# Where the last FFN's post-norm gain is applied to the final split accumulator block (tail accumulation and output store)

A Trainium2 kernel in Tile, reviewed for correctness before it was run.

## The reference

~~~python
import math
import jax, jax.numpy as jnp
from jax import lax
import numpy as np
D_MODEL = 2048
BATCH = 1
SEQ = 256
DEPTH = 2
CHUNK = 64
Q_BLOCK = 128
N_MIXERS = 2
N_ATTN = (DEPTH + 1) // 2
N_RWKV = DEPTH // 2
DA_HEADS = 8
DA_HEAD_DIM = D_MODEL // DA_HEADS // 2
DA_V_DIM = 2 * DA_HEAD_DIM
ROT_DIM = DA_HEAD_DIM // 4
ROPE_THETA = 500000.0
DA_SUBLN_EPS = 1e-5
RW_HEAD = 64
RW_HEADS = D_MODEL // RW_HEAD
LORA_DECAY = 96
LORA_A = 96
LORA_GATE = 256
GN_EPS = 64e-5
FFN = 4 * D_MODEL
EPS = 1e-6
NEG_INF = -1e30
kernel_name = "hybrid_diffattn_rwkv7_sqrelu_stream"
def rms_norm(x, g, eps=EPS):
    xf = x.astype(jnp.float32)
    y = xf * lax.rsqrt(jnp.mean(xf * xf, axis=-1, keepdims=True) + eps)
    return (y * g.astype(jnp.float32)).astype(x.dtype)
def rope_partial(x, pos):
    half = ROT_DIM // 2
    inv_freq = ROPE_THETA ** (-jnp.arange(half, dtype=jnp.float32) * (2.0 / ROT_DIM))
    ang = pos[:, None] * inv_freq[None, :]
    cos = jnp.cos(ang)[None, :, None, :].astype(x.dtype)
    sin = jnp.sin(ang)[None, :, None, :].astype(x.dtype)
    x1 = x[..., :half]
    x2 = x[..., half:ROT_DIM]
    xp = x[..., ROT_DIM:]
    return jnp.concatenate([x1 * cos - x2 * sin, x2 * cos + x1 * sin, xp], axis=-1)
def diff_attention(h, wq, wk, wv, wo, lam_vecs, subln_g, lambda_init):
    B, S, _ = h.shape
    q = (h @ wq).reshape(B, S, 2 * DA_HEADS, DA_HEAD_DIM)
    k = (h @ wk).reshape(B, S, 2 * DA_HEADS, DA_HEAD_DIM)
    v = (h @ wv).reshape(B, S, DA_HEADS, DA_V_DIM)
    pos = jnp.arange(S, dtype=jnp.float32)
    q = rope_partial(q, pos) * (DA_HEAD_DIM ** -0.5)
    k = rope_partial(k, pos)
    lv = lam_vecs.astype(jnp.float32)
    lam = jnp.exp(jnp.sum(lv[0] * lv[1])) - jnp.exp(jnp.sum(lv[2] * lv[3])) + lambda_init
    outs = []
    for qb in range(S // Q_BLOCK):
        q0 = qb * Q_BLOCK
        k_end = q0 + Q_BLOCK
        s = jnp.einsum('bqhd,bkhd->bhqk', q[:, q0:k_end], k[:, :k_end]).astype(jnp.float32)
        q_chunk = (q0 + jnp.arange(Q_BLOCK)) // CHUNK
        k_chunk = jnp.arange(k_end) // CHUNK
        allowed = k_chunk[None, :] <= q_chunk[:, None]
        s = jnp.where(allowed[None, None], s, NEG_INF)
        p = jax.nn.softmax(s, axis=-1).reshape(B, DA_HEADS, 2, Q_BLOCK, k_end)
        pd = (p[:, :, 0] - lam * p[:, :, 1]).astype(v.dtype)
        outs.append(jnp.einsum('bhqk,bkhe->bqhe', pd, v[:, :k_end]))
    o = jnp.concatenate(outs, axis=1)
    o = rms_norm(o, subln_g, DA_SUBLN_EPS) * (1.0 - lambda_init)
    return o.reshape(B, S, DA_HEADS * DA_V_DIM) @ wo
def rwkv7_time_mix(h, mix, wr, wk, wv, wo, w0, w1, w2, a0, a1, a2, g1, g2,
                   k_k, k_a, r_k, lnx_g, lnx_b):
    B, S, D = h.shape
    f32 = jnp.float32
    xx = jnp.pad(h, ((0, 0), (1, 0), (0, 0)))[:, :-1] - h
    xr = h + xx * mix[0]
    xw = h + xx * mix[1]
    xk = h + xx * mix[2]
    xv = h + xx * mix[3]
    xa = h + xx * mix[4]
    xg = h + xx * mix[5]
    r = xr @ wr
    w = -jax.nn.softplus(-(w0 + jnp.tanh(xw @ w1) @ w2)) - 0.5
    k = xk @ wk
    v = xv @ wv
    a = jax.nn.sigmoid(a0 + (xa @ a1) @ a2)
    g = jax.nn.sigmoid(xg @ g1) @ g2
    def heads(t):
        return t.reshape(B, S, RW_HEADS, RW_HEAD).astype(f32)
    kk = heads(k * k_k)
    kk = kk / jnp.maximum(jnp.sqrt(jnp.sum(kk * kk, axis=-1, keepdims=True)), 1e-12)
    k = k * (1.0 + (a - 1.0) * k_a)
    r_h, k_h, v_h, a_h = heads(r), heads(k), heads(v), heads(a)
    decay = jnp.exp(-jnp.exp(heads(w)))
    def step(state, inp):
        rt, wt, kt, vt, kkt, at = inp
        sa = jnp.einsum('bhvk,bhk->bhv', state, -kkt)
        state = (state * wt[:, :, None, :]
                 + sa[..., None] * (kkt * at)[:, :, None, :]
                 + vt[..., None] * kt[:, :, None, :])
        yt = jnp.einsum('bhvk,bhk->bhv', state, rt)
        return state, yt
    xs = tuple(jnp.moveaxis(t, 1, 0) for t in (r_h, decay, k_h, v_h, kk, a_h))
    state0 = jnp.zeros((B, RW_HEADS, RW_HEAD, RW_HEAD), f32)
    _, y = lax.scan(step, state0, xs)
    y = jnp.moveaxis(y, 0, 1)
    mu = jnp.mean(y, axis=-1, keepdims=True)
    var = jnp.mean(jnp.square(y - mu), axis=-1, keepdims=True)
    y = ((y - mu) * lax.rsqrt(var + GN_EPS)).reshape(B, S, D)
    y = y * lnx_g.astype(f32) + lnx_b.astype(f32)
    bonus = jnp.sum(r_h * k_h * r_k.astype(f32), axis=-1, keepdims=True) * v_h
    out = (y + bonus.reshape(B, S, D)).astype(h.dtype) * g
    return out @ wo
def sqrelu_mlp(h, w1, w2):
    u = jax.nn.relu(h @ w1)
    return (u * u) @ w2
def setup_inputs(seed: int = 0) -> dict:
    key = jax.random.key(seed)
    ks = iter(jax.random.split(key, 48))
    f32 = jnp.float32
    def nrm(shape, scale):
        return jax.random.normal(next(ks), shape, f32) * scale
    def gain(shape):
        return 1.0 + 0.02 * jax.random.normal(next(ks), shape, f32)
    D = D_MODEL
    sd = D ** -0.5
    return {
        "x": nrm((BATCH, SEQ, D), 1.0),
        "g_pre_mix": gain((DEPTH, D)),
        "g_post_mix": gain((DEPTH, D)),
        "g_pre_ffn": gain((DEPTH, D)),
        "g_post_ffn": gain((DEPTH, D)),
        "ffn_w1": nrm((DEPTH, D, FFN), sd),
        "ffn_w2": nrm((DEPTH, FFN, D), FFN ** -0.5),
        "da_wq": nrm((N_ATTN, D, 2 * DA_HEADS * DA_HEAD_DIM), sd),
        "da_wk": nrm((N_ATTN, D, 2 * DA_HEADS * DA_HEAD_DIM), sd),
        "da_wv": nrm((N_ATTN, D, DA_HEADS * DA_V_DIM), sd),
        "da_wo": nrm((N_ATTN, DA_HEADS * DA_V_DIM, D), sd),
        "da_lambda": nrm((N_ATTN, 4, DA_HEAD_DIM), 0.1),
        "da_subln": gain((N_ATTN, DA_V_DIM)),
        "rw_mix": jax.random.uniform(next(ks), (N_RWKV, 6, D), f32),
        "rw_wr": nrm((N_RWKV, D, D), sd),
        "rw_wk": nrm((N_RWKV, D, D), sd),
        "rw_wv": nrm((N_RWKV, D, D), sd),
        "rw_wo": nrm((N_RWKV, D, D), sd),
        "rw_w0": jax.random.uniform(next(ks), (N_RWKV, D), f32, -6.0, -1.0),
        "rw_w1": nrm((N_RWKV, D, LORA_DECAY), sd),
        "rw_w2": nrm((N_RWKV, LORA_DECAY, D), 0.1 * LORA_DECAY ** -0.5),
        "rw_a0": nrm((N_RWKV, D), 0.1),
        "rw_a1": nrm((N_RWKV, D, LORA_A), sd),
        "rw_a2": nrm((N_RWKV, LORA_A, D), 0.1 * LORA_A ** -0.5),
        "rw_g1": nrm((N_RWKV, D, LORA_GATE), sd),
        "rw_g2": nrm((N_RWKV, LORA_GATE, D), LORA_GATE ** -0.5),
        "rw_kk": 0.85 + 0.05 * jax.random.normal(next(ks), (N_RWKV, D), f32),
        "rw_ka": gain((N_RWKV, D)),
        "rw_rk": nrm((N_RWKV, RW_HEADS, RW_HEAD), 0.1),
        "rw_lnx_g": gain((N_RWKV, D)),
        "rw_lnx_b": nrm((N_RWKV, D), 0.01),
    }
def reference(x, g_pre_mix, g_post_mix, g_pre_ffn, g_post_ffn, ffn_w1, ffn_w2,
              da_wq, da_wk, da_wv, da_wo, da_lambda, da_subln,
              rw_mix, rw_wr, rw_wk, rw_wv, rw_wo, rw_w0, rw_w1, rw_w2,
              rw_a0, rw_a1, rw_a2, rw_g1, rw_g2, rw_kk, rw_ka, rw_rk,
              rw_lnx_g, rw_lnx_b):
    for i in range(DEPTH):
        j = i // N_MIXERS
        hn = rms_norm(x, g_pre_mix[i])
        if i % N_MIXERS == 0:
            lambda_init = 0.8 - 0.6 * math.exp(-0.3 * i)
            m = diff_attention(hn, da_wq[j], da_wk[j], da_wv[j], da_wo[j],
                               da_lambda[j], da_subln[j], lambda_init)
        else:
            m = rwkv7_time_mix(hn, rw_mix[j], rw_wr[j], rw_wk[j], rw_wv[j], rw_wo[j],
                               rw_w0[j], rw_w1[j], rw_w2[j], rw_a0[j], rw_a1[j], rw_a2[j],
                               rw_g1[j], rw_g2[j], rw_kk[j], rw_ka[j], rw_rk[j],
                               rw_lnx_g[j], rw_lnx_b[j])
        x = x + rms_norm(m, g_post_mix[i])
        hn = rms_norm(x, g_pre_ffn[i])
        x = x + rms_norm(sqrelu_mlp(hn, ffn_w1[i], ffn_w2[i]), g_post_ffn[i])
    return x
_drawn_inputs = setup_inputs
def setup_inputs(seed=0):
    import zlib
    import numpy as np
    out = dict(_drawn_inputs(seed))
    spreads = {}
    factors = {'g_pre_ffn': 2.836,
     'g_post_ffn': 3.187,
     'da_subln': 8.956,
     'rw_w1': 8.0,
     'rw_w2': 8.0,
     'rw_lnx_g': 45.592,
     'rw_lnx_b': 64.0,
     'g_post_mix': 2.849,
     'rw_a0': 3.927,
     'rw_a1': 4.36,
     'rw_a2': 4.276,
     'rw_ka': 2.841,
     'rw_rk': 3.976}
    for name, (base, spread) in spreads.items():
        noise = np.random.default_rng([zlib.crc32(name.encode()), seed]).standard_normal(out[name].shape)
        drawn = base * np.exp(spread * noise) if base else spread * noise
        out[name] = __import__('jax').numpy.asarray(drawn.astype(out[name].dtype))
    for name, factor in factors.items():
        out[name] = (out[name] * factor).astype(out[name].dtype)
    return out
~~~

## The kernel before

This version passed the check below.

Parts that the change does not touch are left out, as marked.

~~~python
import math
from contextlib import ExitStack, contextmanager
import numpy as np
import concourse.bass as bass
import concourse.tile as tile
from concourse import mybir
from concourse._compat import with_exitstack
F32 = mybir.dt.float32
F32R = mybir.dt.float32r
I32 = mybir.dt.int32
AF = mybir.ActivationFunctionType
ALU = mybir.AluOpType
AX = mybir.AxisListType
PSUM = bass.MemoryType.PSUM
D = 2048
S = 256
P = 128
KT = D // P
FFN = 4 * D
EPS = 1e-6
SUBLN_EPS = 1e-5
GN_EPS = 64e-5
HD = 128
ROT = 32
RAW = 4
DECAY_C = math.exp(-0.5)
VECS = ["gm0", "gm1", "gf0", "gf1", "mix0", "mix1", "mix2", "mix3", "mix4", "mix5", "w0", "a0", "kk", "ka", "rk", "lng", "lnb"]
class Kern:
    def __init__(self, ctx, tc, a, upto):
# ... lines 30 to 32 left out
        self.cp = ctx.enter_context(tc.tile_pool(name="const", bufs=1))
        self.wp = ctx.enter_context(tc.tile_pool(name="wts", bufs=1))
        self.sm = ctx.enter_context(tc.tile_pool(name="small", bufs=1))
        top = ctx.enter_context(tc.tile_pool(name="top", bufs=1, side="right"))
        self.top = top.tile([P, 120], F32, name="top")
        self.pp = None
        vec = self.cp.tile([P, len(VECS), KT], F32, name="vec")
        nc.scalar.dma_start(vec, a["vec"])
        self.vec = {n: vec[:, i, :] for i, n in enumerate(VECS)}
        self.ident = self.cp.tile([P, P], F32, name="ident")
        nc.gpsimd.dma_start(self.ident, a["c_id"])
        self.ones = self.cp.tile([P, P], F32, name="ones")
        nc.gpsimd.memset(self.ones, 1.0)
        V_ = self.vec
        half = self.cp.tile([P, 5, KT], F32, name="halfv")
# ... lines 48 to 58 left out
    def banks(self, ctx, name, **roles):
        self.pp = ctx.enter_context(self.tc.tile_pool(name=name, bufs=1, space=PSUM))
        self.roles = roles
    def ps(self, role):
        return self.pp.tile([P, 512], F32, name="ps_" + role, tag=role, bufs=self.roles[role])
    def shifted(self, pool, name, o=448):
        t = pool.tile([P, 1024 + 128], F32R, name=name)
        return t[:, o // 4:o // 4 + 1024].rearrange("p (k t) -> p k t", k=4)
    def small(self, n, name):
        return self.sm.tile([P, n], F32, name=name, tag="sm", bufs=48)
# ... lines 69 to 83 left out
    def pair(self):
        return tuple(self.wp.tile([P, 1024], F32R, name="w" + y, tag="w" + y, bufs=4) for y in ("hi", "lo"))
    def parts(self, hi, lo, src, x, eng=None):
        self.nc.scalar.copy(hi[:, x], src[:, x])
        (eng or self.nc.vector).tensor_tensor(lo[:, x], src[:, x], hi[:, x].bitcast(F32), op=ALU.subtract)
    def raw(self, dram):
        out = []
        for x in range(0, dram.shape[-1], 1024):
            w = min(1024, dram.shape[-1] - x)
            raw = self.wp.tile([P, 1024], F32, name="raw", tag="raw", bufs=RAW)[:, :w]
# ... lines 94 to 125 left out
    def row(self, pool, dram, tag="row", bufs=1, width=D):
        r = pool.tile([P, width], F32, name=tag, tag=tag, bufs=bufs)
        self.nc.sync.dma_start(r, dram.partition_broadcast(P))
        return r
    def gains(self, pool, dram):
        def load(c, queue=self.nc.gpsimd):
            g = pool.tile([P, 512], F32, name="gpost", tag="gpost", bufs=2)
            queue.dma_start(g, dram[c * 512:c * 512 + 512].partition_broadcast(P))
            return g
        self.gain = {c: load(c, self.nc.sync) for c in range(2)}
        self.load_gain = load
    def beside(self, gen, delay=0):
# ... lines 138 to 174 left out
        return e
    def mm_b(self, ps, XH, XL, unit, kt0, first, last):
        for m in range(2):
            for half in range(2):
                e = self.mm_bh(ps, XH, XL, unit[half], kt0 // 4 + half, m, first and half == 0, last and half == 1)
                self.tick()
        return e
    def kick(self):
        if not self.due:
            return []
        self.due = False
        with self.behind(self.done):
            return [self.nc.tensor.matmul(self.ps("d")[:, :8], lhsT=self.ident, rhs=self.ident[:, :8], start=True, stop=True)]
    def mm_bh(self, ps, XH, XL, half, c, m, first, last, ks=range(4)):
        nc = self.nc
        wh, wl = (w.rearrange("p (k c) -> p k c", k=4) for w in half)
        cl = slice(m * P, (m + 1) * P)
        for k in ks:
            xh, xl = XH[c][:, k, :], XL[c][:, k, :]
            with self.behind(*self.kick()):
                nc.tensor.matmul(ps[m], lhsT=wh[:, k, cl], rhs=xh, start=first and k == 0, stop=False)
            nc.tensor.matmul(ps[m], lhsT=wh[:, k, cl], rhs=xl, start=False, stop=False)
            e = nc.tensor.matmul(ps[m], lhsT=wl[:, k, cl], rhs=xh, start=False, stop=last and k == 3)
        return e
    def proj_b(self, w, XH, XL, evac, panels=range(8), roles=("mm",), kicks=()):
        for pn in panels:
            self.due = pn in kicks
            ps = [self.ps(roles[pn % len(roles)])[:, :S] for _ in range(2)]
            for u in range(2):
                self.done = self.mm_b(ps, XH, XL, self.unit(w[pn, u]), 8 * u, u == 0, u == 1)
            for m in range(2):
                evac(pn * 2 + m, ps[m])
    def open_x(self, ctx, name, side):
        self.xp = ctx.enter_context(self.tc.tile_pool(name=name, bufs=1, side=side))
        return [self.xp.tile([P, 2, 512], F32, name=f"{name}{c}") for c in range(4)]
    def open_acc(self, ctx, name):
        ap = ctx.enter_context(self.tc.tile_pool(name=name, bufs=1, side="right"))
        self.acc = [ap.tile([P, 2, 512], F32, name=f"{name}{c}") for c in range(4)]
    def square(self, src, ss, scale=1.0):
        junk = self.xp.tile([P, 512], F32, name="junk", tag="junk")[:, :src.shape[-1]]
        return self.nc.scalar.activation(junk, src, AF.Square, scale=scale, accum_out=ss)
    def rms(self, src, t):
        ss = self.small(4, "ss")
        for c in range(4):
            self.sqi = self.square(src[c][:, t, :], ss[:, c:c + 1])
        return self.rms_scale(ss, 1, D, EPS, "pre", 4)
    def spread(self, rs, tmp, role, bufs=1):
        nc = self.nc
        pb = self.ps(role)[:, :S]
        for t in range(2):
            nc.tensor.transpose(pb[:, t * P:(t + 1) * P], rs[t].to_broadcast([P, P]), self.ident)
        return pb
    def gained(self, hi, lo, src, g):
        return (self.nc.scalar.activation(hi, src, AF.Copy, scale=g),
                self.nc.vector.scalar_tensor_tensor(lo, src, g, hi.bitcast(F32), op0=ALU.mult, op1=ALU.subtract))
    @contextmanager
    def behind(self, *ins):
        with ExitStack() as ctx:
            for i in ins:
                ctx.enter_context(self.tc.issue_after(i.ins))
            yield
    def acc_add(self, c, ps, first):
        nc, acc = self.nc, self.acc[c]
        for t in range(2):
            if first:
                nc.scalar.copy(acc[:, t, :], ps[t])
            else:
                nc.vector.tensor_tensor(acc[:, t, :], ps[t], acc[:, t, :], op=ALU.add)
    def acc_last(self, c, ps, xs=None, tmp=None):
        for t in range(2):
            self.acc_tail(c, t, slice(0, 512), ps[t], xs, tmp)
    def acc_tail(self, c, t, x, ps, xs, tmp):
        nc, at = self.nc, self.acc[c][:, t, x]
        if (c, t) == (0, 0):
            self.pss = [self.small(5, "pss") for _ in range(2)]
            self.mom = [[self.small(5, "mom") for _ in range(3)] for _ in range(2)]
            self.got = [0, 0]
            self.tails = [None, None]
        n = self.got[t]
        self.got[t] += 1
        if xs:
            xx, xa, aa = (m[:, n:n + 1] for m in self.mom[t])
            xt = xs[c][:, t, x]
            self.square(xt, xx, D ** -0.5)
        nc.vector.tensor_tensor(at, ps[:, x], at, op=ALU.add)
        self.square(at, self.pss[t][:, n:n + 1])
        if xs or x.start == 0:
            nc.vector.tensor_tensor(at, at, self.gain[c][:, x], op=ALU.mult)
        if t and x.stop == 512 and c < 2:
            self.gain[c + 2] = self.load_gain(c + 2)
        if xs:
            junk = tmp.tile([P, 512], F32, name="junkv", tag="junkv", bufs=1)[:, x]
            e = nc.vector.scalar_tensor_tensor(junk, xt, 2.0 / D, at, op0=ALU.mult, op1=ALU.mult, accum_out=xa)
            self.tails[t] = e, self.square(at, aa, D ** -0.5)
    def rms_ahead(self, t):
        nc, r, n = self.nc, self.post[t], self.got[t]
        xx, xa, aa = (self.small(1, "mom1") for _ in range(3))
        for dst, src in zip((xx, xa, aa), self.mom[t]):
            nc.vector.tensor_reduce(dst, src[:, :n], axis=AX.X, op=ALU.add)
        nc.vector.tensor_scalar_add(xx, xx, EPS)
        v = self.small(1, "pre_v")
        nc.vector.tensor_scalar(v, aa, r, xa, op0=ALU.mult, op1=ALU.add)
        nc.vector.tensor_scalar(v, v, r, xx, op0=ALU.mult, op1=ALU.add)
        nc.vector.tensor_scalar_max(v, v, EPS)
        return self.rsqrt(v, 1, "pre")
    def postnorm(self, xs, after=None, ahead=False):
        nc, acc = self.nc, self.acc
        rs, self.post, self.next = [], [], []
        for t in range(2):
            rs.append(self.rms_scale(self.pss[t][:, :self.got[t]], 1, D, EPS, "post", 4))
            self.post.append(rs[t])
            if ahead:
                with self.behind(self.tails[t][0]):
                    self.next.append(self.rms_ahead(t))
        dg = []
        def part(ps, n, src, right, first, last):
            for t in range(2):
                for k in range(2):
                    x = slice((2 * (n % 2) + k) * P, (2 * (n % 2) + k + 1) * P)
                    nc.tensor.matmul(ps[:, k, t * P:(t + 1) * P], lhsT=src[n // 2][:, t, x], rhs=right[t],
                                     start=first and t + k == 0, stop=last and t + k == 2)
        def turn(n, role):
            ps = self.ps(role).rearrange("p (k t) -> p k t", k=2)
            part(ps, n, xs, [self.ident] * 2, True, False)
            def finish():
                if not dg:
                    for t in range(2):
                        dg.append(self.xp.tile([P, P], F32, name=f"dgp{t}"))
                        self.dgi = nc.vector.tensor_scalar_mul(dg[t], self.ident, rs[t])
                part(ps, n, acc, dg, False, True)
                return ps
            return finish
        def diagonals(t, room):
            both = self.small(1, "both")
            nc.vector.tensor_tensor(both, rs[t], self.next[t], op=ALU.mult)
            dg.append(self.xp.tile([P, P], F32, name=f"dgp{t}"))
            dg.append(room)
            for d, sc in zip(dg[-2:], (self.next[t], both)):
                self.dgi = nc.vector.tensor_scalar_mul(d, self.ident, sc)
        def scaled(ps, n, t):
            for k in range(2):
                x = slice((2 * (n % 2) + k) * P, (2 * (n % 2) + k + 1) * P)
                for y, src in enumerate((xs, acc)):
                    nc.tensor.matmul(ps[:, k, t * P:(t + 1) * P], lhsT=src[n // 2][:, t, x], rhs=dg[2 * t + y],
                                     start=t + k + y == 0, stop=t + k + y == 3)
        def turned(n, role):
            ps = self.ps(role).rearrange("p (k t) -> p k t", k=2)
            for t in range(2):
                for k in range(2):
                    x = slice((2 * (n % 2) + k) * P, (2 * (n % 2) + k + 1) * P)
                    nc.tensor.transpose(ps[:, k, t * P:(t + 1) * P], xs[n // 2][:, t, x], self.ident)
            return ps
        def update(c, t, aside=False):
            if aside:
                nc.scalar.activation(acc[c][:, t, :], acc[c][:, t, :], AF.Copy, scale=rs[t])
                return nc.gpsimd.tensor_tensor(xs[c][:, t, :], acc[c][:, t, :], xs[c][:, t, :], op=ALU.add)
            return nc.vector.scalar_tensor_tensor(xs[c][:, t, :], acc[c][:, t, :], rs[t], xs[c][:, t, :],
                                                  op0=ALU.mult, op1=ALU.add)
        return turn, turned, update, after, (diagonals, scaled)
    def attention(self, xs):
        nc, a, tc = self.nc, self.a, self.tc
        with ExitStack() as ctx:
            ac = ctx.enter_context(tc.tile_pool(name="at_c", bufs=1))
            vp = ctx.enter_context(tc.tile_pool(name="at_v", bufs=1))
            tmp = ctx.enter_context(tc.tile_pool(name="at_t", bufs=2))
            xhl = ctx.enter_context(tc.tile_pool(name="at_x", bufs=1))
            qkv = ctx.enter_context(tc.tile_pool(name="at_q", bufs=10))
            XH, XL = [], []
            xt = [vp.tile([P, 4, S], F32, name="xt", tag="v", bufs=4) for _ in range(4)]
            pb = self.ps("mm")
            ps0 = [pb[:, S * m:S * m + S] for m in range(2)]
            loads = []
            for c in range(4):
                XH.append(self.shifted(xhl, f"xh{c}"))
                XL.append(self.shifted(xhl, f"xl{c}"))
                raw = self.wp.tile([P, 1024], F32, name="raw", tag="raw", bufs=RAW)
# ... lines 351 to 364 left out
            cst = ac.tile([P, 768], F32, name="cst")
            amask, rc, rsn = cst[:, 0:256], cst[:ROT, 256:512], cst[:ROT, 512:768]
            RB = ac.tile([P, S], F32, name="rb")
# ... lines 368 to 374 left out
            def swapped(t):
                sw = tmp.tile([ROT, 4, S], F32, name="sw", tag="sw", bufs=1)
# ... lines 377 to 384 left out
            QK = [[qkv.tile([P, 4, S], F32, name=f"{n}{c}", tag="qk") for n in "qk"] for c in range(4)]
            Q, K = ([x[i] for x in QK] for i in range(2))
# ... lines 387 to 410 left out
            pr = ac.tile([P, 2, 128], F32, name="pr")
# ... lines 412 to 421 left out
            V, OH, OL = [], [], []
            for c in range(4):
# ... lines 424 to 426 left out
                v = vp.tile([P, 2, 512], F32, name="v", tag="v", bufs=4)
# ... lines 428 to 432 left out
                OH.append(qkv.tile([P, 4, S], F32R, name="oh", tag="qk"))
                OL.append(qkv.tile([P, 4, S], F32R, name="ol", tag="qk"))
# ... lines 435 to 437 left out
            self.gains(ctx.enter_context(tc.tile_pool(name="at_g", bufs=1, side="right")), a["gpost"][0])
# ... lines 439 to 447 left out
    def attn_pair(self, j, qb, Q, K, V, OH, OL, amask, rq, nlam, gsub, tmp):
# ... lines 449 to 455 left out
        s = tmp.tile([P, 2, S], F32, name="s", tag="s")[:, :, :ke]
# ... lines 457 to 467 left out
        pd = tmp.tile([P, S], F32, name="pd", tag="pd")[:, :ke]
# ... lines 469 to 474 left out
        pdT = tmp.tile([P, S], F32, name="pdT", tag="pdT")[:, :ke]
# ... lines 476 to 482 left out
        junk = tmp.tile([P, 256], F32, name="junk2", tag="pd2")
# ... lines 484 to 486 left out
        on = tmp.tile([P, 256], F32, name="on", tag="on")
# ... lines 488 to 497 left out
    def ffn(self, i, xs, fin, store=None):
        nc, a, tc = self.nc, self.a, self.tc
        w1, w2 = a["ffn1"][i], a["ffn2"][i]
        with ExitStack() as ctx:
            pool = ctx.enter_context(tc.tile_pool(name=f"ff{i}", bufs=8))
            tmp = ctx.enter_context(tc.tile_pool(name=f"ff{i}_t", bufs=2))
            xhl = ctx.enter_context(tc.tile_pool(name=f"ff{i}_x", bufs=1))
            XH, XL = ([self.shifted(xhl, f"fx{y}{c}") for c in range(4)] for y in "hl")
# ... lines 506 to 535 left out
            RB = xhl.tile([P, S], F32, name="frb")
# ... lines 537 to 539 left out
            if after:
                after()
                self.open_acc(ctx, f"acc{i}")
            for fb in range(4):
                UH, UL = [], []
                def evac(m, ps):
                    m = m % 16
                    if m % 4 == 0:
                        UH.append(pool.tile([P, 4, S], F32R, name="uh", tag="pan"))
                        UL.append(pool.tile([P, 4, S], F32R, name="ul", tag="pan"))
                    r = tmp.tile([P, S], F32, name="r", tag="r", bufs=3)
# ... lines 551 to 559 left out
                if fb == 3:
                    self.gains(ctx.enter_context(tc.tile_pool(name=f"ff{i}_g", bufs=1, side="right")), a["gpostf"][i])
# ... lines 562 to 593 left out
    def rwkv(self, xs, fin, xctx, pctx):
        nc, a, tc = self.nc, self.a, self.tc
        outer = ExitStack()
        pool = outer.enter_context(tc.tile_pool(name="rw", bufs=1))
        self.tri = pool.tile([P, P], F32, name="tri")
        nc.gpsimd.dma_start(self.tri, a["c_rw"][:, 0:P])
        V_ = self.vec
        self.HG = tuple(pool.tile([P, 2, S], F32R, name=f"hg{y}") for y in "hl")
        self.PL = [pool.tile([P, 4, 4], F32, name=f"PL{g}") for g in range(4)]
        self.bon = [pool.tile([P, 2, 8], F32, name=f"bon{g}") for g in range(4)]
        dr = outer.enter_context(tc.tile_pool(name="rwd", bufs=1, space=bass.MemoryType.DRAM))
        xd = [dr.tile([P, 2, 512], F32, name=f"xd{c}") for c in range(4)]
        self.kbd = [dr.tile([P, 4, 4, 64], F32, name=f"kbd{c}") for c in range(8)]
        self.ard = [dr.tile([P, 8, 2, 64], F32, name=f"ard{c}") for c in range(8)]
        self.md = [dr.tile([P, 32, 32], F32, name=f"md{i}") for i in range(2)]
        self.ttd = [dr.tile([P, 32, 32], F32, name=f"ttd{i}") for i in range(2)]
        self.tnd = [dr.tile([64, 32, 32], F32, name=f"tnd{i}") for i in range(2)]
# ... lines 611 to 614 left out
        with ExitStack() as kc:
            rp = kc.enter_context(tc.tile_pool(name="rr", bufs=1))
            cst = rp.tile([P, 880], F32, name="rcst")
# ... lines 618 to 621 left out
            self.HW, self.HA = (tuple(rp.tile([P, 1, S], F32R, name=f"h{x}{y}") for y in "hl") for x in "wa")
            R = [rp.tile([P, 4, S], F32, name=f"r{c}") for c in range(4)]
            mix = kc.enter_context(tc.tile_pool(name="rmix", bufs=8))
            with ExitStack() as ctx:
                lt = ctx.enter_context(tc.tile_pool(name="rp_l", bufs=2))
                xp = ctx.enter_context(tc.tile_pool(name="rp_x", bufs=1))
                pj = ctx.enter_context(tc.tile_pool(name="rp", bufs=1))
                XX = [xp.tile([P, 4, S], F32, name=f"xx{c}") for c in range(4)]
                HN = [pj.tile([P, 4, S + 1], F32, name=f"hnT{c}") for c in range(4)]
                tmp = ctx.enter_context(tc.tile_pool(name="rp_t", bufs=6))
# ... lines 632 to 636 left out
                def mixed(i, c):
                    m = tmp.tile([P, 4, S], F32, name="m", tag="m")
# ... lines 639 to 642 left out
                def pair(mp, tag):
                    return tuple([mp.tile([P, 4, S], F32R, name=f"m{y}", tag=tag, bufs=8) for _ in range(4)] for y in "hl")
                def mixed_split(i, mp, tag, eng=nc.vector):
                    MH, ML = pair(mp, tag)
# ... lines 647 to 649 left out
                def lora(i, w, n, hid):
                    M = [mixed(i, c) for c in range(4)]
# ... lines 652 to 659 left out
                    for m in range(n):
                        t = lt.tile([P, S], F32, name="t", tag="t")
# ... lines 662 to 667 left out
                MH, ML = pair(mix, "mix")
# ... lines 669 to 678 left out
                dgr = lt.tile([P, S], F32, name="dgr", tag="t")
# ... lines 680 to 696 left out
                for c in range(4):
                    m = tmp.tile([P, 4, S], F32, name="m", tag="m")
# ... lines 699 to 752 left out
                xvp = vctx.enter_context(tc.tile_pool(name="rxv", bufs=1, side="right"))
# ... lines 754 to 756 left out
                VH, VL = mixed_split(3, xvp, "xv")
# ... lines 758 to 762 left out
                MH, ML = mixed_split(2, mix, "mix")
            inv = vctx.enter_context(tc.tile_pool(name="rinv", bufs=1, side="right"))
            tmp = kc.enter_context(tc.tile_pool(name="rk_t", bufs=1))
            kcur = [None]
            def ev_k(m, ps):
                g, q = m // 4, (m // 2) % 2
                if m % 2 == 0:
                    kcur[0] = tmp.tile([P, 2, S], F32, name="kr", tag="kr")
# ... lines 771 to 773 left out
            v0 = inv.tile([P, 2, 512], F32, name="v0")
# ... lines 775 to 782 left out
            def load(pn):
                l2 = self.raw(a["l2"][pn // 2, 0][:, 512 * (pn % 2):512 * (pn % 2) + 512])[0]
                un[pn] += [tmp.tile([P, 512], F32R, name=f"l2{y}", tag=f"l2{y}") for y in "hl"]
# ... lines 786 to 809 left out
            V = []
# ... lines 811 to 813 left out
        ld = outer.enter_context(tc.tile_pool(name="rs_l", bufs=1))
        sp = outer.enter_context(tc.tile_pool(name="rs", bufs=1))
        self.mid = None
        pre, OH, OL = {}, {}, {}
        G = {}
        def pres():
            for g in range(4):
                yield from self.after(lambda: g < 1 or ("kbt", g - 1) in done)
                yield from self.after(lambda: g < 2 or ("chain", g - 2) in done)
                pre[g] = yield from self.scan_pre(g, ld, sp)
                done.add(("pre", g))
        def emit(g, t, o):
            if g not in OH:
                OH[g] = self.mid.tile([P, 4, S], F32R, name="roh", tag="oT", bufs=6)
                OL[g] = self.mid.tile([P, 4, S], F32R, name="rol", tag="oT", bufs=6)
# ... lines 829 to 831 left out
        def norm(g, t, *args):
            if t == 0:
                G[g] = []
                def gate():
                    yield from self.after(lambda: g == 0 or ("norm", g - 1, 1) in done)
                    yield from self.gate(g, sp, G[g])
                    done.add(("gate", g))
# ... lines 839 to 843 left out
            else:
                yield from self.after(lambda: g < 3 or ("wo", g - 3) in done)
                emit(g, t, o)
            done.add(("norm", g, t))
# ... lines 848 to 856 left out
        for c in range(1, 4):
            vpanel(c)(sp.tile([P, 2, 512], F32, name="v", tag="v", bufs=3))
        self.wait(lambda: ("inv", 1) in done and ("norm", 0, 1) in done)
        vctx.close()
        self.mid = mid = mctx.enter_context(tc.tile_pool(name="rm", bufs=1, side="right"))
        self.acc = [mid.tile([P, 2, 512], F32, name=f"racc{c}") for c in range(4)]
        for h in held:
            emit(*h)
        def wo(g):
            self.wait(lambda: ("out", g, 0) in done and ("out", g, 1) in done)
            for c in range(4):
                ps = [self.ps("a" if g < 2 or c % 2 else "mm") for _ in range(2)]
                X = [{g: x[g]} for x in (OH, OL)]
                self.mm_a(ps, *X, self.unit(a["rwo"][g, c]), 4 * g, True, True)
# ... lines 871 to 884 left out
        def after():
            mctx.close()
            self.acc = None
        return xs, lambda: self.postnorm(xs, after)
    def decays(self, g, q, tmp, rq, un):
        nc, V_ = self.nc, self.vec
        self.op = {}
        def T2(name, bufs=1):
            self.op[name] = tmp.tile([P, 2, S], F32, name=name, tag=name, bufs=bufs)
# ... lines 894 to 916 left out
        ar = self.op["ar"] = tmp.tile([P, 8, 2, 64], F32, name="ar", tag="AR", bufs=2)
# ... lines 918 to 924 left out
    def scan_operands(self, g, q, tmp, rq, kq):
        nc, V_ = self.nc, self.vec
        def T2(name, bufs=1):
            return tmp.tile([P, 2, S], F32, name=name, tag=name, bufs=bufs)
# ... lines 929 to 936 left out
        kb = tmp.tile([P, 4, 4, 64], F32, name="kb", tag="KB", bufs=2)
# ... lines 938 to 959 left out
        rnx = tmp.tile([P, 512], F32, name="rnx", tag="rnx")
# ... lines 961 to 984 left out
        ms = tmp.tile([P, 8, 64], F32, name="ms", tag="ms")
# ... lines 986 to 992 left out
    def inverse_blocks(self, part, sp):
        nc = self.nc
        eng, queue = [(nc.vector, nc.scalar), (nc.gpsimd, nc.gpsimd)][part]
        MT = sp.tile([P, 32, 32], F32, name="MT", tag="MT")
        queue.dma_start(MT, self.md[part])
        TN = sp.tile([P, 32, 32], F32, name="TN", tag="TN")
# ... lines 999 to 1001 left out
        for j in range(31):
            n, w = 31 - j, j + 1
            pd = sp.tile([P, 256], F32, name="pd", tag="pd", bufs=1)
# ... lines 1005 to 1009 left out
        TT = sp.tile([P, 32, 32], F32, name="TT", tag="MT")
# ... lines 1011 to 1016 left out
    def scan_pre(self, g, ld, sp):
        nc = self.nc
        KB, AR = [], []
        for q in range(2):
            kb = ld.tile([P, 4, 4, 64], F32, name="kb2", tag="KB", bufs=2)
            ar = ld.tile([P, 8, 2, 64], F32, name="ar2", tag="AR", bufs=4)
# ... lines 1023 to 1030 left out
        QT = []
        for pr_ in range(4):
# ... lines 1033 to 1039 left out
            for e in range(2):
                qt = sp.tile([P, 4, 128], F32, name="qt", tag="QT", bufs=16)
# ... lines 1042 to 1050 left out
    def scan_chain(self, g, sp, pre, v, norm, done):
        nc, a = self.nc, self.a
        KB, AR, QT = pre
# ... lines 1054 to 1058 left out
        TP = sp.tile([P, 8, 2, 64], F32, name="TP", tag="TP")
        T1 = sp.tile([P, 8, 2, 32], F32, name="T1", tag="W")
        VU = sp.tile([P, 4, 512], F32, name="VU", tag="VU")
# ... lines 1062 to 1073 left out
        KBT = []
        for pr_ in range(4):
# ... lines 1076 to 1078 left out
            kt_ = sp.tile([P, 3, 128], F32, name="kbt", tag="KBT", bufs=4)
# ... lines 1080 to 1102 left out
        W = sp.tile([P, 512], F32, name="W", tag="W")
        SB = sp.tile([P, 4, 128], F32, name="SB", tag="SB")
        SD = sp.tile([P, 4, 64], F32, name="SD", tag="SD")
# ... lines 1106 to 1162 left out
    def gate(self, g, sp, G):
# ... lines 1164 to 1167 left out
        G.append(sp.tile([P, 4, S], F32, name="G", tag="G"))
# ... lines 1169 to 1180 left out
    def group_norm(self, g, t, sp, yps, v, G, room, live):
# ... lines 1182 to 1185 left out
        nc.vector.tensor_reduce(mu, y8, axis=AX.X, op=ALU.add)
        nc.vector.tensor_scalar_mul(mu, mu, 1.0 / 64)
        YN = sp.tile([P, 512], F32, name="YN", tag="YN")
        BV = sp.tile([P, 512], F32, name="BV", tag="BV")
        yn = YN.rearrange("p (h x) -> p h x", h=8)
        nc.vector.tensor_tensor(yn, y8, mu.unsqueeze(2).to_broadcast(bc), op=ALU.subtract)
        bv = BV.rearrange("p (h x) -> p h x", h=8)
        nc.scalar.activation(bv, yn, AF.Square)
        vs = self.small(8, "vs")
        nc.vector.tensor_reduce(vs, bv, axis=AX.X, op=ALU.add)
        rs = self.rms_scale(vs, 8, 64, GN_EPS, "gn")
        nc.vector.tensor_tensor(yn, yn, rs.unsqueeze(2).to_broadcast(bc), op=ALU.mult)
        nc.vector.tensor_tensor(bv, v[:, t, :].rearrange("p (h x) -> p h x", h=8),
                                self.bon[g][:, t, :].unsqueeze(2).to_broadcast(bc), op=ALU.mult)
        yield 6
        yield from self.after(room)
        live.add((g, t))
        o = sp.tile([P, 4, P], F32, name="o", tag="o", bufs=3)
        pT = self.ps("d")
        for j in range(4):
            nc.tensor.transpose(pT[:, j * P:(j + 1) * P], YN[:, j * P:(j + 1) * P], self.ident)
        for j in range(4):
            kt = 4 * g + j
            nc.scalar.activation(o[:, j, :], pT[:, j * P:(j + 1) * P], AF.Identity,
                                 scale=self.vec["lng"][:, kt:kt + 1], bias=self.vec["lnb"][:, kt:kt + 1])
        yield 0
        pT = self.ps("d")
        for j in range(4):
            nc.tensor.transpose(pT[:, j * P:(j + 1) * P], BV[:, j * P:(j + 1) * P], self.ident)
        nc.vector.tensor_tensor(o, o, pT.rearrange("p (j t) -> p j t", j=4), op=ALU.add)
        nc.gpsimd.tensor_tensor(o, o, G[0][:, :, t * P:(t + 1) * P], op=ALU.mult)
        yield 3
        return o
@with_exitstack
def tile_kernel(ctx, tc, a, out, upto=4):
    nc = tc.nc
    kn = Kern(ctx, tc, a, upto)
    xctx, pctx = ExitStack(), ExitStack()
    xs = kn.open_x(xctx, "x1", "right")
    kn.open_acc(xctx, "acc1")
    kn.banks(pctx, "ps1", mm=3, a=2, b=1, c=1, d=1)
    fin = kn.attention(xs)
    if upto >= 2:
        fin = kn.ffn(0, xs, fin)
    if upto >= 3:
        xs, fin = kn.rwkv(xs, fin, xctx, pctx)
    o = out.rearrange("(t p) (c n) -> c p t n", p=P, n=512)
    def send(c, t, src=None):
        nc.sync.dma_start(o[c][:, t, :], src if src is not None else xs[c][:, t, :])
    def direct(c, t, rs):
        return nc.vector.scalar_tensor_tensor(xs[c][:, t, :], kn.acc[c][:, t, :], rs, xs[c][:, t, :],
                                              op0=ALU.mult, op1=ALU.add)
    def by_sums(role, c, t):
        ps = kn.ps(role)
        with kn.behind(kn.last):
            nc.tensor.matmul(ps, lhsT=kn.ident, rhs=xs[c][:, t, :], start=True, stop=False)
        def finish(dg):
            nc.tensor.matmul(ps, lhsT=dg, rhs=kn.acc[c][:, t, :], start=False, stop=True)
            nc.scalar.copy(xs[c][:, t, :], ps)
        return finish
    scale = []
    def diagonal(t):
        scale.append(kn.rms_scale(kn.pss[t][:, :kn.got[t]], 1, D, EPS, "post", 4))
        dg = kn.xp.tile([P, P], F32, name=f"dgo{t}", tag=f"dgp{t}")
        return dg, nc.vector.tensor_scalar_mul(dg, kn.ident, scale[t])
    dgs = []
    def store(t, stage=0):
        if t == 0 and stage == 0:
            dgs.append(diagonal(0)[0])
            for c in (3, 0):
                e = direct(c, 0, scale[0])
                send(c, 0)
            return e
        elif t == 0:
            direct(1, 0, scale[0])
            send(1, 0)
        else:
            one = by_sums("c", 2, 0)
            one(dgs[0])
            send(2, 0)
            two = [by_sums("bd"[c], c, 1) for c in range(2)]
            dg, _ = diagonal(1)
            e = direct(2, 1, scale[1])
            send(2, 1)
            two[0](dg)
            send(0, 1)
            at = kn.acc[3][:, 1, 256:]
            with kn.behind(e):
                nc.vector.tensor_tensor(at, at, kn.gain[3][:, 256:], op=ALU.mult)
            direct(3, 1, scale[1])
            send(3, 1)
            two[1](dg)
            send(1, 1)
    if upto >= 4:
        kn.ffn(1, xs, fin, store)
        after = None
    else:
        _, _, update, after, _ = fin()
        for t in range(2):
            for c in range(4):
                update(c, t)
                nc.sync.dma_start(o[c][:, t, :], xs[c][:, t, :])
    if after:
        after()
    pctx.close()
    xctx.close()
def _units_a(w):
    k, n = w.shape
    return np.ascontiguousarray(w.reshape(k // 512, 4, P, n // 512, 512).transpose(0, 3, 2, 1, 4)).reshape(
        k // 512, n // 512, P, 2048)
def _units_b(w):
    k, n = w.shape
    return np.ascontiguousarray(w.reshape(k // 1024, 8, P, n // 256, 256).transpose(3, 0, 2, 1, 4)).reshape(
        n // 256, k // 1024, P, 2048)
def _pad(w, rows, cols):
    out = np.zeros((rows, cols), w.dtype)
    out[:w.shape[0], :w.shape[1]] = w
    return out
def _constants():
    f = np.float32
    pos = np.arange(S, dtype=np.float32)
    inv = (500000.0 ** (-np.arange(ROT // 2, dtype=np.float32) * np.float32(2.0 / ROT))).astype(f)
    ang = (inv[:, None] * pos[None, :]).astype(f)
    cos, sin = np.cos(ang).astype(f), np.sin(ang).astype(f)
    at = np.zeros((P, 768), f)
    at[:64, 192:256] = -1e30
    at[:ROT, 256:512] = np.concatenate([cos, cos])
    at[:ROT, 512:768] = np.concatenate([-sin, sin])
    s = np.arange(P)[:, None] % 64
    t = np.arange(64)[None, :]
    rw = np.zeros((P, 904), f)
    rw[:, 0:64] = s < t
    rw[:, 64:128] = s <= t
    rw[:, 128:640] = (np.arange(512) % 64 != 0)[None, :]
    for i in range(2):
        for h in range(4):
            rw[:, 640 + 4 * i + h] = (2 * i + np.arange(P) // 64) == h
            rw[h, 648 + P * i:648 + P * (i + 1)] = (2 * i + np.arange(P) // 64) == h
    return np.eye(P, dtype=f), at, rw
def _layout(x, g_pre_mix, g_post_mix, g_pre_ffn, g_post_ffn, ffn_w1, ffn_w2, da_wq, da_wk, da_wv, da_wo,
            da_lambda, da_subln, rw_mix, rw_wr, rw_wk, rw_wv, rw_wo, rw_w0, rw_w1, rw_w2, rw_a0, rw_a1, rw_a2,
            rw_g1, rw_g2, rw_kk, rw_ka, rw_rk, rw_lnx_g, rw_lnx_b):
    A = {}
    A["x"] = x[0]
    A["xT"] = x[0].T.reshape(4, 4, P, S).transpose(0, 2, 1, 3)
    A["gpost"], A["gpostf"] = g_post_mix, g_post_ffn
    A["ffn1"] = np.stack([_units_b(w) for w in ffn_w1])
    A["ffn2"] = np.stack([_units_a(w) for w in ffn_w2])
    A["wq"], A["wk"] = _units_b(da_wq[0]), _units_b(da_wk[0])
    A["wv"], A["wo"] = _units_a(da_wv[0]), _units_a(da_wo[0])
    A["lam"], A["subln"] = da_lambda[0].reshape(-1), da_subln[0]
    A["rwr"], A["rwk"] = _units_b(rw_wr[0]), _units_b(rw_wk[0])
    A["rwv"], A["rwo"] = _units_a(rw_wv[0]), _units_a(rw_wo[0])
    A["lg1"] = _units_b(rw_g1[0])[0]
    for n, w in (("lw1", rw_w1[0]), ("la1", rw_a1[0])):
        A[n] = _pad(w, D, P).reshape(KT, P, P).transpose(1, 0, 2).reshape(1, P, 2048)
    wa = np.stack([_pad(rw_w2[0], P, D), _pad(rw_a2[0], P, D)])
    wa = wa.reshape(2, P, 4, 2, 256).transpose(2, 1, 3, 0, 4).reshape(4, P, 1024)
    g2 = rw_g2[0].reshape(2, P, 4, 512).transpose(2, 1, 0, 3).reshape(4, P, 1024)
    A["l2"] = np.stack([wa, g2], axis=1)
    rows = [g_pre_mix[0], g_pre_mix[1], g_pre_ffn[0], g_pre_ffn[1]] + list(rw_mix[0]) + [rw_w0[0], rw_a0[0], rw_kk[0], rw_ka[0], rw_rk[0].reshape(-1), rw_lnx_g[0], rw_lnx_b[0]]
    A["vec"] = np.stack([r.reshape(KT, P).T for r in rows], axis=1)
    A["c_id"], A["c_at"], A["c_rw"] = _constants()
    return {k: np.ascontiguousarray(v) for k, v in A.items()}
def build(A, upto=4):
    import concourse.bacc as bacc
    nc = bacc.Bacc("TRN2", target_bir_lowering=False, num_devices=1)
    aps = {k: nc.dram_tensor(f"in_{k}", v.shape, mybir.dt.from_np(v.dtype), kind="ExternalInput").ap()
           for k, v in A.items()}
    out = nc.dram_tensor("out_0", (S, D), F32, kind="ExternalOutput").ap()
    with tile.TileContext(nc) as tc:
        tile_kernel(tc, aps, out, upto)
    return nc, {f"in_{k}": v for k, v in A.items()}
def kernel(**inputs):
    from concourse.bass_utils import run_bass_kernel_spmd
# ... lines 1361 to 1364 left out
~~~

## The change

The last accumulator block of the final FFN, chunk 3 of token half 1, is accumulated in two column pieces. Until now the first piece got its post-norm gain in `acc_tail` and the second got it in `store`. The change leaves both pieces ungained in `acc_tail` and applies the gain to the whole 512 columns with one VectorE multiply in `store`, behind the update of chunk 2. This removes one VectorE instruction from the stretch between the last matmuls and the final RMS scale.

~~~diff
--- before.py
+++ after.py
@@ -257,9 +257,9 @@
             xt = xs[c][:, t, x]
             self.square(xt, xx, D ** -0.5)
         nc.vector.tensor_tensor(at, ps[:, x], at, op=ALU.add)
         self.square(at, self.pss[t][:, n:n + 1])
-        if xs or x.start == 0:
+        if xs or (c, t) != (3, 1) or x.stop - x.start == 512:
             nc.vector.tensor_tensor(at, at, self.gain[c][:, x], op=ALU.mult)
         if t and x.stop == 512 and c < 2:
             self.gain[c + 2] = self.load_gain(c + 2)
         if xs:
@@ -1268,11 +1268,11 @@
             e = direct(2, 1, scale[1])
             send(2, 1)
             two[0](dg)
             send(0, 1)
-            at = kn.acc[3][:, 1, 256:]
+            at = kn.acc[3][:, 1, :]
             with kn.behind(e):
-                nc.vector.tensor_tensor(at, at, kn.gain[3][:, 256:], op=ALU.mult)
+                nc.vector.tensor_tensor(at, at, kn.gain[3], op=ALU.mult)
             direct(3, 1, scale[1])
             send(3, 1)
             two[1](dg)
             send(1, 1)
~~~

## The check

The check is the build for the chip, then a run in the instruction-level simulator with its race detector on. The run must end, and the outputs must be finite and agree with the reference within bounds. The ways it can end:

A. it passes
B. a data race: two accesses to the same memory (SBUF, PSUM or DRAM) that nothing orders, a PSUM bank conflict among them
C. a semaphore race: a wait that different increments can meet, or an increment or clear that is not ordered with a wait and can change what the wait sees
D. deadlock or hang: instructions wait on each other for ever, whether the build finds the cycle, the simulator stops, or the run times out
E. NaN or inf turns up in an output or on the way
F. wrong values: finite, but they differ from the reference by more than the check allows
G. a read of memory that was never written or still holds another tile's data, or an access out of bounds
H. the build refuses the kernel: no space, an operand or instruction that the hardware rules do not allow, or a check of the builder such as low-precision accumulation
I. the chip stops the program with an error

## The review, before the run

**Is each element gained exactly once?** This is the main risk, because the new condition must complement the new multiply in `store`.

- With `xs` given, `if xs or ...` still always multiplies, so callers that gather moments are unchanged.
- Through `acc_last`, `x` is `slice(0, 512)` and the width is 512, so the third clause multiplies. The old condition (`x.start == 0`) did the same.
- Without `xs`, only split pieces can differ. The splitting call lies in left-out lines, so its shape has to be inferred.
- `self.pss` has five columns per half, so at most one of the four chunks is cut, and into two pieces.
- The old code skipped any piece with `x.start != 0`, and only `kn.acc[3][:, 1, 256:]` was gained later. That version passed, and `g_post_ffn` is scaled by 3.187, so a missed or doubled gain would have shown.
- The split without `xs` is therefore block (3, 1), cut at 256. Both pieces are 256 wide and both now skip the multiply. `store` then gains columns 0 to 511 once.
- For any other (c, t), the new condition always multiplies. Those blocks are whole, so the result is the same as before.

**Sum of squares.** `self.square(at, self.pss[t][:, n:n + 1])` precedes the gain in `acc_tail`, so it sees the ungained value before and after the change. The scale from `diagonal(1)` is unchanged. The products per element are the same.

**Readers of acc[3][:, 1, 0:256] between tail and store.** `by_sums` reads accumulator blocks (2, 0), (0, 1) and (1, 1). The `direct` calls before the multiply read other blocks. The only shown consumer of (3, 1) is `direct(3, 1, scale[1])`, which is traced after the multiply and gets a RAW dependency from Tile. The left-out FFN lines could hold another reader. Nothing shown suggests one, since the block is not final until `store`.

**Ordering.** The wide multiply writes bytes that two VectorE adds wrote and two ScalarE squares read. All are traced earlier, since `diagonal(1)` needs every column counted by `got[1]`. Tile adds the RAW and WAR waits. `with kn.behind(e)` adds an edge from `direct(2, 1, scale[1])`, an earlier VectorE instruction that reads chunk 2, so no cycle can form.

**Gain buffer.** Tag `gpost` has two slots. Chunks 0 and 2 share one, and chunks 1 and 3 the other. `gain[3]` is loaded after the (1, 1) tail and has no successor. `store` already read its columns 256 to 511. The DMA fills all 512 columns with `partition_broadcast(P)`, so columns 0 to 255 are written. Removing the early read of `gain[3]` frees no slot that a later tile needs.

**Shapes and build rules.** `kn.acc[3][:, 1, :]` is [128, 512], and `kn.gain[3]` is a [128, 512] F32 tile. Bare tiles are passed as operands elsewhere, as in `tensor_tensor(o, o, ...)` and `tensor_scalar_mul(dg, kn.ident, ...)`. Both SBUF inputs start at partition 0, so the quadrant rule in the Trainium skill's "VectorE: DVE Perf Modes" is not touched. In-place output over in0 at the same addresses was already used.

**PSUM.** The add from `ps[:, x]` is unchanged and the dropped multiply never read PSUM. Banks and roles `b`, `c` and `d` in `store` keep their order.

**Semaphores.** There are none by hand. The number of DMAs is unchanged, and `send(3, 1)` still follows `direct(3, 1, ...)`.

**NaN or unwritten memory.** Both column halves of (3, 1) are written by `acc_add` and by the tail adds before the wide multiply reads them.

The place that deserves the least trust is the clause `(c, t) != (3, 1) or x.stop - x.start == 512`. It hard-codes which block is split and relies on the call in the left-out lines. The old condition and the old `256:` slice pin that call down.

Chances: A 95%, B 0.7%, C 0.3%, D 0.7%, E 0.2%, F 2%, G 0.5%, H 0.5%, I 0.1%.

Forecast: A

## The result

The version passed the check.

## An earlier try

An earlier version of this change gave wrong values:

~~~text
output 0 (1, 256, 2048): relative error 3.340e-01 (under 2e-2 is asked for); farthest at (0, 173, 1721): 2.0090811252593994 for -12.03612232208252
~~~

From that version to this one:

~~~diff
--- before.py
+++ after.py
@@ -252,19 +252,19 @@
             self.tails = [None, None]
         n = self.got[t]
         self.got[t] += 1
         if xs:
             xx, xa, aa = (m[:, n:n + 1] for m in self.mom[t])
             xt = xs[c][:, t, x]
             self.square(xt, xx, D ** -0.5)
         nc.vector.tensor_tensor(at, ps[:, x], at, op=ALU.add)
         self.square(at, self.pss[t][:, n:n + 1])
-        if xs or (c, t) != (3, 1):
+        if xs or (c, t) != (3, 1) or x.stop - x.start == 512:
             nc.vector.tensor_tensor(at, at, self.gain[c][:, x], op=ALU.mult)
         if t and x.stop == 512 and c < 2:
             self.gain[c + 2] = self.load_gain(c + 2)
         if xs:
             junk = tmp.tile([P, 512], F32, name="junkv", tag="junkv", bufs=1)[:, x]
             e = nc.vector.scalar_tensor_tensor(junk, xt, 2.0 / D, at, op0=ALU.mult, op1=ALU.mult, accum_out=xa)
             self.tails[t] = e, self.square(at, aa, D ** -0.5)
     def rms_ahead(self, t):
         nc, r, n = self.nc, self.post[t], self.got[t]
~~~

## Which parts matter

Each of these was run through the same check:

- the change without its part at lines 261 to 261 (from `if xs or x.start == 0:`) of the kernel before: gave wrong values ("output 0 (1, 256, 2048): relative error 2.817e-01 (under 2e-2 is asked for); farthest at (0, 194, 1711): -41.82502365112305 for -14.57375717163086")
- the change without its part at lines 1272 to 1274 (from `at = kn.acc[3][:, 1, 256:]`) of the kernel before: gave wrong values ("output 0 (1, 256, 2048): relative error 8.849e-02 (under 2e-2 is asked for); farthest at (0, 194, 1711): -6.162842750549316 for -14.57375717163086")

## Why

**One gain per element in the last block.** The risk is in two lines that must complement each other. In `acc_tail` the condition is now `if xs or (c, t) != (3, 1) or x.stop - x.start == 512:`, and in `store` the multiply is `nc.vector.tensor_tensor(at, at, kn.gain[3], op=ALU.mult)` over `kn.acc[3][:, 1, :]`. The call that cuts block (3, 1) is in a left-out line. The kernel before passed with the tail gaining only pieces with `x.start == 0` and `store` gaining `256:`, so the cut is at 256. Neither piece is 512 wide, both skip the tail multiply, and `store` gains all 512 columns once.

The two runs with a part left out show both halves of this pairing.

- With the old condition and the new store, columns 0 to 255 of the block are gained twice. The farthest element is (0, 194, 1711). Token 194 lies in half 1, and 1711 − 1536 = 175 lies in the first piece of chunk 3. It reads -41.825 where -14.574 is due.
- With the new condition and the old store, the same piece gets no gain, and the same element reads -6.163.

These three numbers fix the three unknowns of one model. Let the output be r + gⁿ·A, where A is the scaled branch value and n counts the gains. Then g = (41.825 − 14.574) / (14.574 − 6.163) = 27.251 / 8.411, about 3.24. `g_post_ffn` is drawn near 1 and multiplied by 3.187, so 3.24 is a plausible gain. The values for n = 0, 1 and 2 are the second run, the reference and the first run.

**Every other caller.** `acc_last` passes `slice(0, 512)` with `xs=None` by default, and `acc_tail` is a shared method of `Kern`, while `store` is handed only to `kn.ffn(1, xs, fin, store)`. The earlier try used `if xs or (c, t) != (3, 1):`. It differs from the passing version only for a whole block (3, 1) without `xs`. That block lost its gain, and nothing gained it later.

The error was 3.340e-01, farthest at (0, 173, 1721). Token 173 is again in half 1 and column 1721 is in chunk 3. The clause `or x.stop - x.start == 512` restores the multiply there. It cannot gain the last FFN's block twice, because that block arrives in two 256-wide pieces.

**Scale.** `self.square(at, self.pss[t][:, n:n + 1])` stands before the gain, so the sums of squares see ungained values in both versions, and `diagonal(1)` computes the same scale.

**Ordering.** The tail adds write the block, the squares read it, the wide multiply rewrites it, and `direct(3, 1, scale[1])` reads it. All are traced in that order on the same tile, so the dependencies follow. `kn.behind(e)` only adds an edge from an earlier VectorE instruction, so it closes no cycle. The race detector reported nothing.

**Gain tile.** `gpost` has two slots, and `gain[3]` is the last load into its slot. All 512 columns are filled by `partition_broadcast(P)`, so reading columns 0 to 255 later is safe.

**Not settled.** The runs do not say which caller passes the whole block without `xs`, because those lines are left out. No timing was shown, so any gain in speed is not run.

## On a chip

No chip run is shown. The wide multiply and `direct(3, 1, scale[1])` are a VectorE write followed by a VectorE read of the same bytes. The Trainium skill's "VectorE: DVE Perf Modes" reports stale reads on trn2 for the forms of such a pair that were measured without a wait, so a chip run relies on the wait that the build emits there.

## The review in hindsight

The deciding step was right: "Both pieces are 256 wide and both now skip the multiply. `store` then gains columns 0 to 511 once." The review recovered the hidden cut from the old condition and the old `256:` slice, and the two runs with a part left out bear this out. It also checked the whole-block path, "the width is 512, so the third clause multiplies", in substance the clause whose absence broke the earlier try, and it named the expression that holds this clause as the place deserving least trust. It placed the square before the gain, which keeps the scale unchanged.

One thing was left unsaid. The review did not spell out that dropping the width clause would strip the gain from block (3, 1) in another stage that never reaches `store`. That does not affect the forecast.

## What to carry to other kernels

When an operation is moved out of a shared helper into one caller's later code, list every other caller that reaches the same branch and check that it still gets the operation exactly once. The earlier try keyed the skip on the absence of `xs` and the block index, without the width, and stripped the gain from a whole block that no later code would gain. Check the skip and its later replacement as a pair, column by column: either one alone gave no gain or a double gain. If earlier passing code splits the work, its slices can pin down a call that cannot be seen.
